# A change to a kernel

A Trainium2 kernel in raw Bass. Each change is traced through the code before it is run; then its result is given, and at the end why.

## The inputs

From the reference program:

~~~python
D_MODEL = 1024
BATCH = 1
SEQ = 256
DEPTH = 2
DEC_BATCH = 8
DEC_SEQ = 8
PAST_LEN = 2048
PAGE_SIZE = 128
N_EVEN = (DEPTH + 1) // 2
N_ODD = DEPTH // 2
NORM_EPS = 1e-6
MLA_HEADS = 8
MLA_NOPE = 64
MLA_ROPE = 32
MLA_V = 64
MLA_Q_RANK = 384
MLA_KV_RANK = 256
MLA_LAT = MLA_KV_RANK + MLA_ROPE
MLA_SCALE = (MLA_NOPE + MLA_ROPE) ** -0.5
ROPE_THETA = 10000.0
Q_BLOCK = 128
RWKV_HEADS = 8
RWKV_HEAD = 64
RWKV_DIM = RWKV_HEADS * RWKV_HEAD
RWKV_W_LORA = 64
RWKV_A_LORA = 64
RWKV_G_LORA = 128
RWKV_PROJ = 3 * RWKV_DIM + RWKV_W_LORA + RWKV_A_LORA + RWKV_G_LORA
RWKV_SPLITS = [RWKV_DIM, 2 * RWKV_DIM, 3 * RWKV_DIM, 3 * RWKV_DIM + RWKV_W_LORA, 3 * RWKV_DIM + RWKV_W_LORA + RWKV_A_LORA]
RWKV_LN_EPS = 64e-5
EVEN_IN = MLA_Q_RANK + MLA_LAT + RWKV_PROJ
EVEN_MIX = MLA_HEADS * MLA_V + RWKV_DIM
GLA_HEADS = 4
GLA_DK = 128
GLA_DV = 256
GLA_KDIM = GLA_HEADS * GLA_DK
GLA_VDIM = GLA_HEADS * GLA_DV
GLA_GATE_RANK = 16
GLA_GATE_NORM = 16.0
GLA_CHUNK = 64
D_FF = 2816
~~~

The reference program's inputs, by name, type and shape:

~~~text
x_prompt: float32 [1, 256, 1024]
x_sample: float32 [8, 8, 1024]
cache_mla: float32 [1, 160, 128, 288]
state_rwkv: float32 [1, 8, 8, 64, 64]
state_rwkv_shift: float32 [1, 8, 1792]
state_gla: float32 [1, 8, 4, 128, 256]
page_table: int32 [8, 16]
norm_mix_even: float32 [1, 1024]
norm_ffn_even: float32 [1, 1024]
w_in_even: float32 [1, 1024, 2464]
mla_q_norm: float32 [1, 384]
mla_kv_norm: float32 [1, 256]
mla_w_uq: float32 [1, 384, 768]
mla_w_uk: float32 [1, 256, 8, 64]
mla_w_uv: float32 [1, 256, 8, 64]
rwkv_mu: float32 [1, 1792]
rwkv_w0: float32 [1, 512]
rwkv_w2: float32 [1, 64, 512]
rwkv_a0: float32 [1, 512]
rwkv_a2: float32 [1, 64, 512]
rwkv_g2: float32 [1, 128, 512]
rwkv_k_k: float32 [1, 8, 64]
rwkv_k_a: float32 [1, 8, 64]
rwkv_r_k: float32 [1, 8, 64]
rwkv_ln_g: float32 [1, 8, 64]
rwkv_ln_b: float32 [1, 8, 64]
w_out_even: float32 [1, 1024, 1024]
ffn_w_gu_even: float32 [1, 1024, 5632]
ffn_w_down_even: float32 [1, 2816, 1024]
norm_mix_odd: float32 [1, 1024]
norm_ffn_odd: float32 [1, 1024]
w_in_odd: float32 [1, 1024, 3088]
gla_a2: float32 [1, 16, 512]
gla_ab: float32 [1, 512]
gla_norm: float32 [1, 4, 256]
w_out_odd: float32 [1, 1024, 1024]
moe_router: float32 [1, 1024, 8]
moe_w_gu: float32 [1, 8, 1024, 7168]
moe_w_down: float32 [1, 8, 3584, 1024]
final_norm: float32 [1024]
~~~

## The kernel

This version passes the check below. Parts that the changes do not touch are left out, as marked.

~~~python
from contextlib import ExitStack
import numpy as np
import concourse.bass as bass
from concourse import mybir
F32 = mybir.dt.float32
F32R = mybir.dt.float32r
I32 = mybir.dt.int32
ALU = mybir.AluOpType
ACT = mybir.ActivationFunctionType
AX_X = mybir.AxisListType.X
P = 128
D = 1024
DC = D // P
SEQ, NB, DS = 256, 8, 8
TOK = SEQ + NB * DS
TILES = [(0, P), (P, P), (2 * P, NB * DS)]
PAST, PAGE = 2048, 128
NPAGE = PAST // PAGE
H = 8
NOPE, ROPE, VD = 64, 32, 64
QR, KVR = 384, 256
LAT = KVR + ROPE
# ... lines 23 to 32 left out
DFF, DFE = 2816, 3584
# ... lines 34 to 105 left out
    cols, at, parts = {}, 0, []
# ... lines 107 to 114 left out
        self.sem, self.n = sem, 0
def done(eng, ins, sig):
    ins.then_inc(sig.sem, 1)
    sig.n += 1
    eng.wait_ge(sig.sem, sig.n)
    return sig.n
def model(nc, A, O):
# ... lines 122 to 124 left out
    def sem(name):
        names[0] += 1
        layer_sems.append(nc.alloc_semaphore(f"{name}_{names[0]}"))
        return layer_sems[-1]
# ... lines 129 to 137 left out
    def sbuf(scope, name, shape, dt=F32):
        names[0] += 1
        return scope.enter_context(nc.sbuf_tensor(f"{name}_{names[0]}", shape, dt))
    with ctx:
        CC, _ = constants()
        consts = sbuf(ctx, "consts", [P, sum(n for _, n in CC.values())])
        def C(name, rows=P, lo=0, hi=None):
# ... lines 145 to 182 left out
        at, r_ = 0, []
# ... lines 184 to 206 left out
        def store(eng, dst, src):
            eng.dma_start(dst, src).then_inc(stored.sem, 16)
            stored.n += 16
        def load(eng, dst, src, sig):
            eng.dma_start(dst, src).then_inc(sig.sem, 16)
# ... lines 212 to 239 left out
        def rms_steps(name, src, chunks, gain, dst, width, eps=EPS, bank=7, scratch=None):
# ... lines 241 to 265 left out
        def projection(name, w_dram, pieces, outs, src, norm=None):
            NS, NSP, NBK = 4, 3, 8
            with ExitStack() as st:
# ... lines 269 to 273 left out
                landed = [sem(f"{name}_landed{i}") for i in range(NS)]
# ... lines 275 to 280 left out
                def shape(n):
                    _, _, width, tile, _, _ = outs[n]
                    return ps[n % NBK][0:width, 0:TOK] if tile is None else ps[n % NBK][0:TILES[tile][1], 0:width]
                def take(eng, which, pieces_from, pieces_to):
                    for n, (piece, _, _, _, who, fn) in enumerate(outs):
                        if who == which and pieces_from <= piece < pieces_to:
                            eng.wait_ge(full, n + 1)
                            fn(eng, shape(n)).then_inc(taken[who], 1)
                with nc.Block() as block:
                    @block.sync
                    def _(sp):
                        w = w_dram.rearrange("(c p) n -> p c n", p=P)
                        for i, (at, n) in enumerate(pieces):
                            if i >= NS:
                                sp.wait_ge(split, i - NS + 1)
                            sp.dma_start(view(ring, i % NS, i), w[:, :, at:at + n]).then_inc(landed[i % NS], 16)
                    @block.scalar
                    def _(s):
                        if norm:
                            norm[2](s)
                        for i in range(len(pieces)):
                            if i >= NSP:
                                s.wait_ge(full, sum(o[0] <= i - NSP for o in outs))
                            s.wait_ge(landed[i % NS], 16 * (i // NS + 1))
# ... lines 305 to 341 left out
        with ExitStack() as ev:
# ... lines 343 to 348 left out
            with ExitStack() as ml:
# ... lines 350 to 353 left out
                table = sbuf(ml, "page_table", [1, NB * NPAGE], I32)
# ... lines 355 to 359 left out
                with ExitStack() as st:
                    NS, NSP, NBK = 4, 3, 6
# ... lines 362 to 374 left out
                    landed = [sem(f"proj_landed{i}") for i in range(NS)]
# ... lines 376 to 387 left out
                    with nc.Block() as block:
                        @block.sync
                        def _(sp):
                            w = A["w_in_even"][0].rearrange("(c p) n -> p c n", p=P)
                            def load_piece(i):
# ... lines 393 to 395 left out
                                sp.dma_start(piece_view(ring, i % NS, i), w[:, :, at:at + n]).then_inc(landed[i % NS], 16)
                            sp.dma_start(consts[:, 0:257], A["consts"][:, 0:257]).then_inc(ident_in, 16)
                            for t in range(2):
                                sp.dma_start(xtok[t], A["x_prompt"][0, t * P:(t + 1) * P, :]).then_inc(x_in[t], 16)
                            sp.dma_start(xtok[2][0:64, :], A["x_sample"].rearrange("b t d -> (b t) d")).then_inc(x_in[2], 16)
# ... lines 401 to 416 left out
                        def _(t):
                            t.wait_ge(ident_in, 16)
                            for g in range(6):
                                i, half = g // 2, g % 2
# ... lines 421 to 457 left out
                        def _(s):
# ... lines 459 to 463 left out
                            for g in range(0, 6, 2):
                                s.wait_ge(turned, g + 1)
                                i, half = g // 2, g % 2
# ... lines 467 to 471 left out
                            def split_hi(i):
                                if i >= NSP:
                                    s.wait_ge(full, sum(o[0] <= i - NSP for o in outs))
                                s.wait_ge(landed[i % NS], 16 * (i // NS + 1))
# ... lines 476 to 484 left out
                            for i in range(1, len(pieces)):
# ... lines 486 to 489 left out
                                if i == ROOT2_AT:
                                    s.wait_ge(sum2_full, 1)
                                    s.activation(rsq, ps[6][:, 0:TOK], ACT.Sqrt, bias=C("eps"), scale=1.0 / QR)
                                    s.activation(rskv, ps[7][:, 0:TOK], ACT.Sqrt, bias=C("eps"), scale=1.0 / KVR).then_inc(rt2_ready, 1)
                        @block.vector
                        def _(v):
                            for g in range(1, 6, 2):
                                v.wait_ge(turned, g + 1)
                                i, half = g // 2, g % 2
                                r = TILES[i][1]
                                v.tensor_copy(xT[:, 4 * half:4 * half + 4, TILES[i][0]:TILES[i][0] + r],
# ... lines 501 to 512 left out
                            def take(piece):
                                for n, (p_, _, width, dst) in enumerate(outs):
                                    if p_ == piece:
                                        v.wait_ge(full, n + 1)
                                        ins = v.tensor_tensor(dst, ps[n % NBK][0:width, 0:TOK], rstd[0:width, :], ALU.mult)
# ... lines 518 to 528 left out
                            for i in range(2, len(pieces)):
# ... lines 530 to 535 left out
                                for at, rs, dst, chunks, g in ((RSQ_AT, rsq, qcT, 3, "mla_q_norm"), (RSKV_AT, rskv, latT, 2, "mla_kv_norm")):
                                    if i == at:
                                        v.wait_ge(rt2_ready, 1)
                                        dv(v, v.reciprocal(rs, rs))
                                        for k in range(chunks):
                                            v.scalar_tensor_tensor(out=dst[:, k, :], in0=dst[:, k, :], scalar=V(g, k), in1=rs, op0=ALU.mult, op1=ALU.mult)
                            take(len(pieces) - 2)
                            take(len(pieces) - 1)
# ... lines 544 to 549 stand in the diff
                pgR = flat_hT[:, 2 * CB * NQ:2 * CB * NQ + 2 * NPAGE * ROPE].rearrange("p (b n r) -> p b n r", b=2, n=NPAGE)
                olS = mixT[:, 4:8, :].rearrange("p c t -> p (c t)")[:, 0:2 * H * 64].rearrange("p (c h q) -> p c h q", c=2, h=H)
                qsl = [qcT[:, :, :].rearrange("p c t -> p (c t)")[:, 0:512].rearrange("p (b q) -> p b q", b=NB), qhigh[:, :, :]]
                q_dram = nc.dram_tensor("q_rows_dram", [CB, 32, NB * NQ], F32).ap()
                q_in, q_in_pool = [sem(f"q_in_{x}") for x in ("first", "second")], [sem(f"q_in_pool_{x}") for x in ("even", "odd")]
# ... lines 555 to 587 stand in the diff
                         l_full, l_act, l_dve, lk_full, lk_ready, qp_ready) = (sem(x) for x in (
                             "ukt_full", "ukt_ready", "nope_full", "nope_ready", "rope_full", "rope_act", "rope_dve", "krope_full",
                             "krope_ready", "rot_full", "rot_free", "rot_cos", "qlat_full", "qlat_act", "qlat_dve", "latk_full", "latk_ready", "qp_ready"))
# ... lines 591 to 594 left out
                        top = sbuf(st, "prompt_max", [P, H, 2])
                        ntop = sbuf(st, "prompt_bias", [P, H, 2])
                        tot = sbuf(st, "prompt_sum", [P, H, 2])
                        inv = sbuf(st, "prompt_inv", [P, H, 2])
                        q_rope = sbuf(st, "q_rope", [ROPE, NB, NQ])
                        shifted = sbuf(st, "shifted", [P, TOK])
                        (p_score, p_top, p_exp, p_prob, p_turn, p_col, p_val, p_ol, p_uv, p_mix, q_turned, q_low, q_stored, table_ready, last_taken) = (
                            sem(x) for x in ("p_score", "p_top", "p_exp", "p_prob", "p_turn", "p_col", "p_val", "p_ol", "p_uv", "p_mix",
                                             "q_turned", "q_compact", "q_stored", "table_ready", "last_cols_taken"))
                        STEPS = H + 4
                        with nc.Block() as block:
                            @block.sync
# ... lines 607 to 613 stand in the diff
                                sp.wait_ge(q_low, 2)
                                for c in range(2):
                                    sp.dma_start(q_dram[4 * c:4 * c + 4].rearrange("c r q -> (c r) q"), qsl[c].rearrange("p b q -> p (b q)")).then_inc(q_stored, 16)
                                sp.wait_ge(q_turned, 2)
                                sp.dma_start(q_dram[CB - 1], q_rope[:, :, :].rearrange("p b q -> p (b q)")).then_inc(q_stored, 16)
# ... lines 619 to 624 stand in the diff
                                g.wait_ge(r_dve, 1)
                                po(g, g.tensor_tensor(qpT[:, :, :], qpe, C("cos").rearrange("p (o t) -> p o t", o=1).to_broadcast([P, 2, TOK]), ALU.mult))
                                g.wait_ge(rot_free, 2)
                                po(g, g.tensor_tensor(qpT[:, :, :], qpT[:, :, :], qsw, ALU.add))
                                g.sem_inc(qp_ready, 1)
                                g.wait_ge(l_act, H)
                                g.wait_ge(l_dve, H)
                                for c in range(2):
                                    g.tensor_copy(qsl[c].rearrange("p b (h t) -> p b h t", h=H),
                                                  qlT[:, c, :, SEQ:TOK].rearrange("p h (b t) -> p b h t", b=NB)).then_inc(q_low, 1)
# ... lines 635 to 644 left out
                            def _(t):
# ... lines 646 to 650 left out
                                for pr in range(4):
                                    for c in range(2):
                                        mm = t.transpose(ps[4 + pr // 2][:, (pr % 2) * KVR + c * P:(pr % 2) * KVR + (c + 1) * P],
# ... lines 654 to 662 left out
                                for i in range(2 * H):
# ... lines 664 to 668 left out
                                    t.matmul(ps[i % 4][:, 0:TOK], ukT[(h % 2) * 64:(h % 2) * 64 + 64, h // 2, c * P:(c + 1) * P],
                                             qnT[(h % 2) * 64:(h % 2) * 64 + 64, h // 2, :], start=True, stop=True).then_inc(l_full, 1)
# ... lines 671 to 676 left out
                                    if i == 11:
                                        t.wait_ge(kro_ready, 1)
                                        t.wait_ge(rot_free, 2)
                                        for i_, (lo, r) in enumerate(TILES):
                                            for c_ in range(2):
                                                t.transpose(ps[4 + i_][0:r, c_ * P:(c_ + 1) * P], latT[:, c_, lo:lo + r], C("ident"))
                                            t.transpose(ps[4 + i_][0:r, KVR:LAT], kroT[0:ROPE, lo:lo + r], C("ident", ROPE, 0, ROPE)).then_inc(lk_full, 1)
                                def scores(h):
                                    if h >= 3:
                                        t.wait_ge(p_exp, h - 2)
                                    for q0, k1, at in ((0, P, 0), (P, SEQ, P)):
                                        for c in range(3):
                                            rows = slice(ROPE * (h % 4), ROPE * (h % 4) + ROPE)
                                            if c < 2:
                                                t.matmul(ps[h % 3][:, at:at + k1], qlT[:, c, h, q0:q0 + P], latT[:, c, 0:k1], start=(c == 0), stop=False)
# ... lines 692 to 694 left out
                                    mm.then_inc(p_score, 1)
# ... lines 696 to 723 left out
                                t.wait_ge(l_act, H)
                                t.wait_ge(l_dve, H)
# ... lines 726 to 742 left out
                            def _(s):
                                for i in range(4):
                                    s.wait_ge(n_full, i + 1)
                                    s.activation(qnT[:, i, :], ps[i][:, 0:TOK], ACT.Copy).then_inc(n_ready, 1)
                                s.wait_ge(r_full, 1)
                                s.activation(qpe[:, 0, :], ps[6][:, 0:TOK], ACT.Copy).then_inc(r_act, 1)
                                for i in range(0, 2 * H, 2):
                                    s.wait_ge(l_full, i + 1)
                                    s.activation(qlT[:, 0, i // 2, :], ps[i % 4][:, 0:TOK], ACT.Copy).then_inc(l_act, 1)
                                for i, (lo, r) in enumerate(TILES):
                                    s.wait_ge(lk_full, i + 1)
                                    s.activation(latK[0:r, i, :], ps[4 + i][0:r, 0:LAT], ACT.Copy).then_inc(lk_ready, 1)
                                for h in range(STEPS + 1):
                                    if h < H:
# ... lines 757 to 763 left out
                                    if 0 <= h - 2 < H:
# ... lines 765 to 774 left out
                            def _(v):
                                v.wait_ge(table_in.sem, 16)
                                v.tensor_scalar(table[:, :], table[:, :], 0, A["cache_mla"].shape[1] - 1, ALU.max, ALU.min).then_inc(table_ready, 1)
# ... lines 778 to 781 left out
                                for g in range(2):
                                    last = v.tensor_copy(ukT[:, 2 * g:2 * g + 2, :], ps[4 + g][:, :].rearrange("p (a c) -> p a c", a=2))
# ... lines 784 to 790 left out
                                for i in range(1, 2 * H, 2):
                                    v.wait_ge(l_full, i + 1)
                                    v.tensor_copy(qlT[:, 1, i // 2, :], ps[i % 4][:, 0:TOK]).then_inc(l_dve, 1)
# ... lines 794 to 798 left out
                                v.tensor_copy(q_rope[:, :, :].rearrange("p b (h t) -> p b h t", h=H),
                                              ps[7][0:ROPE, :].rearrange("p (h b t) -> p b h t", h=H, b=NB)).then_inc(q_turned, 1)
                                for h in range(STEPS + 1):
                                    if 0 <= h - 4 < H:
# ... lines 803 to 807 left out
                                    if h < H:
                                        v.wait_ge(p_score, h + 1)
# ... lines 810 to 815 left out
                                    if 0 <= h - 1 < H:
                                        o = h - 1
                                        v.wait_ge(p_exp, o + 1)
                                        dv(v, v.reciprocal(inv[:, o, :], tot[:, o, :]))
# ... lines 820 to 830 stand in the diff
                    prnew = mw[0:NQ, 3 * HALF * P + 2 * NQ:3 * HALF * P + 4 * NQ].rearrange("p (b q) -> p b q", b=2)
                    orow = mixT[:, 4:8, :].rearrange("p c t -> p (c t)")[:, 2 * H * 64:2 * H * 64 + KVR]
                    small = sbuf(st, "srows", [P, 8 + 2 + 8 * NB])
# ... lines 834 to 837 left out
                    (s_full, mx_ready, ex_ready, pt_full, pt_taken, new_full, new_taken, other_full, gap_ready, part_ready, total_ready, both_full, weight_ready,
                     v_half, v_full, o_ready, ot_full, ol_ready, zeroed, pg_turned, ov_full) = (
                        sem(x) for x in ("sscore_full", "smax_ready", "sexp_ready", "probs_turned", "probs_taken", "newprobs_turned", "newprobs_taken",
                                         "other_max_full", "max_gap_ready", "part_ready", "part_total_ready", "both_totals_full", "weight_ready",
                                         "values_half", "values_full", "orow_ready", "orow_turned", "olat_ready", "newkeys_zeroed", "pages_turned", "ov_full"))
# ... lines 843 to 866 stand in the diff
                                t.wait_ge(q_in[b] if b < 2 else q_in_pool[b % 2], 64 * max(b // 2, 1))
                                if b >= 2:
                                    t.wait_ge(pg_turned, NT * (b - 1))
                                t.wait_ge(ex_ready, b)
                                for c in range(CB):
                                    for half in range(2):
                                        few = slice(HALF * half, HALF * half + HALF)
                                        for k in range(4):
                                            rows = slice(32 * k, 32 * k + 32)
                                            keys = pgT[rows, b % 2, few, 32 * c:32 * c + 32] if c < CB - 1 else pgR[rows, b % 2, few, :]
                                            t.matmul(ps[k][64 * half:64 * half + 64, 0:256].rearrange("p (i r) -> p i r", i=HALF), qrep[rows, b % 2, c, :], keys,
                                                     start=(c == 0), stop=(c == CB - 1), tile_position=(32 * k, 64 * half))
                                new = slice(SEQ + b * DS, SEQ + (b + 1) * DS)
# ... lines 880 to 883 left out
                            def turn_probs(b):
                                t.wait_ge(ex_ready, b + 1)
                                t.wait_ge(pt_taken, 2 * b)
                                for i in range(HALF):
# ... lines 888 to 896 left out
                            def turn_new(b):
                                t.wait_ge(gap_ready, b + 1)
                                t.transpose(SMALL[0:NQ, 192:192 + NQ], pad[:, b % 2, :], C("ident", NQ, 0, NQ)).then_inc(new_full, 1)
# ... lines 900 to 903 left out
                            def values(b, quads):
                                t.wait_ge(pt_taken, 2 * b + quads + 1)
                                if quads == 0:
                                    t.wait_ge(o_ready, b)
# ... lines 908 to 914 stand in the diff
                                t.wait_ge(new_taken, b + 1)
                                t.matmul(VAL[0:64, 0:KVR], prnew[:, b % 2, :], latK[0:NQ, 2, 0:KVR], start=False, stop=True).then_inc(v_full, 1)
# ... lines 917 to 952 left out
                        def _(v):
                            def maximum(b):
# ... lines 955 to 957 left out
                                dv(v, v.tensor_reduce(mx2[0:NQ, 1:2], snew, AX_X, ALU.max))
                                dv(v, v.tensor_reduce(mrow[:, b:b + 1], mx2, AX_X, ALU.max))
# ... lines 960 to 966 stand in the diff
                            for b in range(NB):
                                turns(b + 2, (0, 1))
                                if b + 1 < NB:
                                    maximum(b + 1)
                                v.wait_ge(other_full, b + 1)
                                v.scalar_tensor_tensor(out=gap[:, b:b + 1], in0=SMALL[:, 128:129], scalar=mrow[:, b:b + 1], in1=mrow[:, b:b + 1],
                                                       op0=ALU.max, op1=ALU.subtract).then_inc(gap_ready, 1)
                                turns(b + 2, (2,))
                                v.wait_ge(part_ready, b + 1)
                                v.scalar_tensor_tensor(out=total[:, b:b + 1], in0=esum[:, b, 0:1], scalar=esum[:, b, 1:2], in1=part[:, b:b + 1],
                                                       op0=ALU.add, op1=ALU.mult).then_inc(total_ready, 1)
                                turns(b + 2, (3, 4))
                                v.wait_ge(both_full, b + 1)
                                dv(v, v.reciprocal(weight[:, b:b + 1], SMALL[:, 129:130]))
                                v.tensor_tensor(weight[:, b:b + 1], weight[:, b:b + 1], part[:, b:b + 1], ALU.mult).then_inc(weight_ready, 1)
                            v.wait_ge(ov_full, 1)
                            dv(v, v.tensor_copy(mixT[:, 0:4, SEQ:TOK], ps[4][:, 0:256].rearrange("p (g t) -> p g t", g=4)))
                        @block.scalar
                        def _(s):
                            def exponentials(b):
                                s.wait_ge(mx_ready, b + 1)
                                s.wait_ge(pt_full, 2 * b)
                                s.wait_ge(zeroed, b + 1)
                                s.activation(Prow.rearrange("p (i k r) -> p k i r", i=HALF, k=4), BIG.rearrange("p k (i r) -> p k i r", i=HALF), ACT.Exp,
                                             bias=bias[:, b:b + 1], scale=SCALE, accum_out=esum[:, b, 0:1])
                                s.activation(pad[:, b % 2, b * DS:(b + 1) * DS], snew, ACT.Exp, bias=bias[0:NQ, b:b + 1], scale=SCALE,
                                             accum_out=esum[0:NQ, b, 1:2]).then_inc(ex_ready, 1)
                            def out_row(b):
                                s.wait_ge(weight_ready, b + 1)
                                s.wait_ge(v_full, b + 1)
                                s.activation(orow, VAL[:, 0:KVR], ACT.Copy, scale=weight[:, b:b + 1]).then_inc(o_ready, 1)
                            def out_cols(b):
                                s.wait_ge(ot_full, b + 1)
                                s.activation(olS[:, :, :, b * DS:(b + 1) * DS], SMALL[:, 0:2 * NQ].rearrange("p (c h q) -> p c h q", c=2, h=H), ACT.Copy)\
                                 .then_inc(ol_ready, 1)
                            exponentials(0)
                            for b in range(NB):
# ... lines 1004 to 1012 left out
                                s.wait_ge(new_full, b + 1)
# ... lines 1014 to 1021 left out
            with ExitStack() as rk:
# ... lines 1023 to 1032 left out
                with ExitStack() as st:
# ... lines 1034 to 1047 left out
                    (sh_full, lr_full, lr_ready, mixed, st_full, st_free, tg_ready, lo_full, lo_act, sq_ready,
                     kk_full, kk_var, kk_root, rn_ready, rx_ready, bc_full, kk_ready, ex_in, ex_out, bo_ready, bo_full, b_ready, k_ready, bks_ready, bonus_ready,
                     v_full, v_taken, row_full, row_act, ar_ready) = (sem(x) for x in (
# ... lines 1051 to 1069 left out
                    with nc.Block() as block:
# ... lines 1071 to 1187 left out
                        def _(s):
# ... lines 1189 to 1191 left out
                            for n in range(8):
                                s.wait_ge(lo_full, n + 1)
                                c = n % 4
                                dst, bias = (t3, "rwkv_w0") if n < 4 else (t5, "rwkv_a0")
                                s.activation(dst[:, c, :], ps[c][:, 0:TOK], ACT.Sigmoid, bias=V(bias, c)).then_inc(lo_act, 1)
# ... lines 1197 to 1199 left out
                            for i in range(3):
                                s.wait_ge(v_full, i + 1)
# ... lines 1202 to 1223 left out
                        def _(t):
# ... lines 1225 to 1249 left out
                            for i, (lo, r) in enumerate(TILES):
# ... lines 1251 to 1255 left out
                                mm.then_inc(v_full, 1)
# ... lines 1257 to 1333 left out
                with ExitStack() as st:
# ... lines 1335 to 1358 left out
                    def four(bank, at):
# ... lines 1360 to 1482 left out
                    def _(v):
# ... lines 1484 to 1489 left out
                        def advance(c):
# ... lines 1491 to 1493 left out
                            v.tensor_tensor(ST[:, c + 1, :, :], Q[:, c, :, :], four(7, 0), ALU.add).then_inc(s_sum, 1)
                            v.wait_ge(s_sum, c)
                            v.tensor_tensor(ST[:, c + 1, :, :], ST[:, c + 1, :, :], decayed(c), ALU.mult).then_inc(s_ready, 1)
                        def y_add(c):
                            v.wait_ge(y_full, 1 if c == 1 else NCH - 1)
                            v.tensor_tensor(yv[:, :, chunk(c)], yv[:, :, chunk(c)], four(2 + c // 2, 256 * (c % 2)), ALU.add).then_inc(y_added, 1)
# ... lines 1500 to 1526 left out
                        v.tensor_tensor(ST[:, 1, :, :], four(Q_BANK[0], 0), decayed(0), ALU.mult).then_inc(s_ready, 1)
                        v.tensor_copy(yv[:, :, chunk(0)], four(Q_BANK[0], 256)).then_inc(q_dve, 1)
# ... lines 1529 to 1538 left out
                        v.tensor_copy(yv[:, :, chunk(2)], four(Q_BANK[2], 256)).then_inc(q_dve, 1)
# ... lines 1540 to 1542 left out
                        v.tensor_tensor(yv[:, :, SEQ:TOK], SY[:, :, 1, :], four(5, 0), ALU.add).then_inc(y2_ready, 1)
# ... lines 1544 to 1551 left out
                    def _(s):
# ... lines 1553 to 1562 left out
                        for c in (1, 3):
                            s.wait_ge(q_full, c // 2 + 1)
                            s.activation(Q[:, c, :, :], four(Q_BANK[c], 0), ACT.Copy)
                            s.activation(yv[:, :, chunk(c)], four(Q_BANK[c], 256), ACT.Copy).then_inc(q_act, 1)
# ... lines 1567 to 1574 left out
        with ExitStack() as od:
            FC, GU, KG, HALF = DFF // P, DFF // 256, DC // 2, 2048
# ... lines 1577 to 1606 left out
            with ExitStack() as st:
                NS, NSP = 4, 3
# ... lines 1609 to 1631 left out
                landed = [sem(f"landed{n}") for n in range(NS)]
# ... lines 1633 to 1641 left out
                def consumed(i):
                    if i < GU0:
                        return full, 2 * (i + 1)
                    if i < ODD0:
                        half = 0 if i < DN0 else dn[i - DN0][0]
# ... lines 1647 to 1659 left out
                with seam:
                    @block.sync
                    def _(sp):
# ... lines 1663 to 1668 left out
                        for i in range(PIECES):
# ... lines 1670 to 1679 left out
                            dst = ring[:, i % NS, 0:size(i)]
                            if i < GU0:
                                sp.dma_start(dst.rearrange("p (c n) -> p c n", c=DC), w_out[:, :, 256 * i:256 * (i + 1)]).then_inc(landed[i % NS], 16)
                            elif i < DN0:
                                g, half = divmod(i - GU0, 2)
                                for a in range(2):
                                    sp.dma_start(dst.rearrange("p (c a n) -> p c a n", c=KG, a=2)[:, :, a, :],
                                                 w_gu[:, KG * half:KG * (half + 1), a, g * 256:(g + 1) * 256]).then_inc(landed[i % NS], 16)
                            elif i < ODD0:
                                half, k, n = dn[i - DN0]
                                sp.dma_start(dst.rearrange("p (c n) -> p c n", c=n), w_dn[:, k:k + n, 512 * half:512 * (half + 1)]).then_inc(landed[i % NS], 16)
                            else:
                                at, n = odd[i - ODD0]
                                sp.dma_start(dst.rearrange("p (c n) -> p c n", c=DC), w_odd[:, :, at:at + n]).then_inc(landed[i % NS], 16)
                            if i == ODD0 + 3:
                                sp.wait_ge(dn_full, 8)
                                sp.dma_start(ga2, A["gla_a2"][0]).then_inc(ga_in, 16)
# ... lines 1697 to 1700 left out
                    def _(t):
# ... lines 1702 to 1739 left out
                        for i in range(GU0, DN0):
                            g, half = divmod(i - GU0, 2)
# ... lines 1742 to 1759 left out
                        for i in range(DN0, ODD0):
                            half, k0, n = dn[i - DN0]
# ... lines 1762 to 1775 left out
                        for n, (piece, at, width, tile, _) in enumerate(outs):
# ... lines 1777 to 1793 left out
                            if 0 <= wave < 4:
                                pair, quad = divmod(wave, 2)
# ... lines 1796 to 1833 left out
                    def _(s):
                        def split_hi(i):
                            if i >= NSP:
                                s.wait_ge(*consumed(i - NSP))
                            s.wait_ge(landed[i % NS], 16 * sum(landings[i % NS:i + 1:NS]))
# ... lines 1839 to 1910 left out
                    def _(v):
# ... lines 1912 to 1930 left out
                        def chain(wave):
                            pair, quad = divmod(wave, 2)
# ... lines 1933 to 2109 left out
            with ExitStack() as st:
                NS, NSP = 4, 3
# ... lines 2112 to 2125 left out
                landed = [sem(f"out_landed{n}") for n in range(NS)]
# ... lines 2127 to 2149 left out
                with nc.Block() as block:
                    @block.sync
                    def _(sp):
                        w_out = A["w_out_odd"][0].rearrange("(c p) n -> p c n", p=P)
                        for i in range(DC):
                            if i >= NS:
                                sp.wait_ge(split, i - NS + 1)
                            sp.dma_start(ring2[:, i % NS, :].rearrange("p (c n) -> p c n", c=DC), w_out[:, :, P * i:P * (i + 1)]).then_inc(landed[i % NS], 16)
                            if i == NS - 1:
                                sp.dma_start(wr, A["moe_router"][0].rearrange("(c p) e -> p c e", p=P)).then_inc(wr_in, 16)
# ... lines 2160 to 2176 left out
                        sp.dma_start(gain_row[:, :], A["final_norm"].rearrange("(o d) -> o d", o=1).to_broadcast([P, D])).then_inc(gain_in, 16)
                        def y_store(job):
                            for y in range(4):
# ... lines 2180 to 2182 left out
                                else:
                                    sp.dma_start(y_jobs[bass.ds(job, 1), :, :, 256 * y:256 * (y + 1)].rearrange("j r s d -> (j r) s d"), src).then_inc(y_out, 16)
# ... lines 2185 to 2204 left out
                        for i, (lo, r) in enumerate(TILES):
                            sp.wait_ge(f_out, i + 1)
                            dst = (O["y_prompt"][0, lo:lo + r, :] if i < 2 else O["y_sample"].rearrange("b t d -> (b t) d"))
# ... lines 2208 to 2210 left out
                    def _(g):
                        for lo in range((STATIC - 1) * CAP, (STATIC + 7) * CAP, SEQ):
                            n = min(SEQ, (STATIC + 7) * CAP - lo)
                            g.dma_start(y_dram[lo:lo + n, :], A["x_prompt"][0, 0:n, :]).then_inc(finite, 16)
                        for i in range(3):
                            g.wait_ge(rows_out[i], 16)
                        def fetch_job(j, base):
# ... lines 2218 to 2222 left out
                            for s_ in range(SG):
                                g.indirect_dma_start(x_rows[:, s_, :], None, x_quarters[:, :], bass.IndirectOffsetOnAxis(x_index[:, s_:s_ + 1], 0)).then_inc(x_landed[s_], 16)
# ... lines 2225 to 2228 left out
                        def first_rows():
                            for i, (lo, r) in enumerate(TILES):
                                g.indirect_dma_start(y_first[i][0:r, :], None, y_dram[:, :], bass.IndirectOffsetOnAxis(y_index[0:r, i, 0:1], 0)).then_inc(first_in, 16)
# ... lines 2232 to 2243 left out
                        for i, (lo, r) in enumerate(TILES):
                            g.indirect_dma_start(y_last[0:r, i, :], None, y_dram[:, :], bass.IndirectOffsetOnAxis(y_index[0:r, i, 1:2], 0)).then_inc(last_in[i], 16)
                    @block.tensor
                    def _(t):
# ... lines 2248 to 2332 left out
                        def rows(n):
# ... lines 2334 to 2437 left out
                    def _(s):
                        def split_hi(i):
                            if i >= NSP:
                                s.wait_ge(full, i - NSP + 1)
                            s.wait_ge(landed[i % NS], 16 * (i // NS + 1))
# ... lines 2443 to 2528 left out
                    def _(v):
# ... lines 2530 to 2669 left out
                        def row_numbers():
                            here, at, two = (hrow[:, lo:lo + 3 * n].rearrange("p (i j) -> p i j", i=3) for lo, n in ((768, MAXJOB), (832, MAXJOB), (896, 2)))
                            for rows, tiles in ((P, slice(0, 2)), (64, slice(2, 3))):
# ... lines 2673 to 2681 left out
                                v.tensor_scalar(y_index[0:rows, tiles, :], two_, 0.0, None, ALU.add).then_inc(index_ready, 1)
# ... lines 2683 to 2764 left out
def kernel(**inputs):
# ... lines 2766 to 2768 left out
    arrays, A, O = {}, {}, {}
    for name, a in list(inputs.items()) + [("consts", constants()[1])]:
        a = np.ascontiguousarray(a)
        arrays[f"in_{name}"] = a
        A[name] = nc.dram_tensor(f"in_{name}", a.shape, mybir.dt.from_np(a.dtype), kind="ExternalInput").ap()
    for name, shape in _OUTS:
        O[name] = nc.dram_tensor(f"out_{name}", shape, F32, kind="ExternalOutput").ap()
# ... lines 2776 to 2778 left out
~~~

## The check

Each version is built for the chip and then run in the instruction-level simulator with its race detector on. The run must end, and the outputs must be finite and agree with the reference within bounds. A version can fail by a data race, a semaphore race, a deadlock, NaN or inf, wrong values, a read of memory that it has not written, or a refusal by the build. The simulator fills memory that was never written with NaN and refuses most reads of bytes that still belong to an earlier tile.

## Change 1, to the kernel above

~~~diff
--- before.py
+++ after.py
@@ -544,6 +544,7 @@
                 pages01 = sbuf(ml, "pages01", [P, 2, NPAGE, LAT])
                 pgT = sbuf(ml, "pgT", [P, 2, NPAGE, KVR])
                 page_in = [[sem(f"page_in{b}_{q}") for q in range(4)] for b in range(4)]
+                page_in_pool = [sem(f"page_in_pool{b}") for b in range(4)]
                 flat_hT = hT[:, :, :].rearrange("p c t -> p (c t)")
                 NQ, CB = H * DS, LAT // 32
                 qrep = flat_hT[:, 0:2 * CB * NQ].rearrange("p (b c q) -> p b c q", b=2, c=CB)
@@ -555,33 +556,42 @@
                 def load_queries(eng, b, landed):
                     for g in range(4):
                         eng.dma_start(qrep[32 * g:32 * g + 32, b % 2, :, :], q_dram[:, :, NQ * b:NQ * (b + 1)].rearrange("c r q -> r c q")).then_inc(landed, 16)
-                def page_rows(b, quads):
+                def page_rows(b, quads, engine=mybir.EngineType.SP):
                     rows = {}
                     for quad in quads:
                         at = b * NPAGE + 4 * quad
                         _, rows[quad] = nc.values_load_multi_w_load_instructions(
-                            table[0:1, at:at + 4], engines=(mybir.EngineType.SP,), min_val=0, max_val=A["cache_mla"].shape[1] - 1,
+                            table[0:1, at:at + 4], engines=(engine,), min_val=0, max_val=A["cache_mla"].shape[1] - 1,
                             skip_runtime_bounds_check_because="VectorE has clamped the table to the pool")
                     return rows
-                def load_pages(sp, b, dst, rows):
+                HALF = NPAGE // 2
+                def load_pages(eng, b, rows, landed=None):
                     for quad in rows:
                         for n in range(4):
-                            sp.dma_start(dst[:, 4 * quad + n, :], A["cache_mla"][0, bass.ds(rows[quad][n], 1)].rearrange("o p c -> (o p) c"))\
-                              .then_inc(page_in[b % 4][quad], 16)
-                QUADS, NT = (0, 2, 1, 3), 5
-                def turn(v, b, pages, e):
-                    quad = QUADS[min(e, 3)]
-                    v.wait_ge(page_in[b % 4][quad], 64 * (b // 4 + 1))
-                    if e < 4:
-                        four = slice(4 * quad, 4 * quad + 4)
-                        return v.transpose(pgT[:, b % 2, four, :], pages[:, four, 0:KVR])
-                    return v.transpose(pgR[:, b % 2, :, :], pages[:, :, KVR:LAT])
+                            eng.dma_start(pages[b % 4][quad // 2][:, 4 * (quad % 2) + n, :], A["cache_mla"][0, bass.ds(rows[quad][n], 1)].rearrange("o p c -> (o p) c"))\
+                               .then_inc(landed or page_in[b % 4][quad], 16)
+                QUADS, NT = (0, 2, 1, 3), 6
+                TURNS = ((0, False), (2, False), (1, False), (1, True), (3, False), (3, True))
+                def turn(v, b, e):
+                    quad, rope = TURNS[e]
+                    if quad == 3 and b >= 4:
+                        v.wait_ge(page_in_pool[b % 4], 64)
+                    else:
+                        v.wait_ge(page_in[b % 4][quad], 64 * (b // 4 + 1))
+                    half = pages[b % 4][quad // 2]
+                    if rope:
+                        return v.transpose(pgR[:, b % 2, HALF * (quad // 2):HALF * (quad // 2) + HALF, :], half[:, :, KVR:LAT])
+                    return v.transpose(pgT[:, b % 2, 4 * quad:4 * quad + 4, :], half[:, 4 * (quad % 2):4 * (quad % 2) + 4, 0:KVR])
                 with ExitStack() as qs:
                     qlT = sbuf(qs, "qlT", [P, 2, H, TOK])
-                    qpT = sbuf(qs, "qpT", [P, 2, TOK])
+                    pages3 = sbuf(qs, "pages3_low", [P, HALF, LAT])
+                    pages = [[pages01[:, b, 0:HALF, :], pages01[:, b, HALF:NPAGE, :]] for b in range(2)]
+                    pages += [[qlT[:, c, :, 0:LAT] for c in range(2)], [pages3[:, :, :], None]]
                     with ExitStack() as st:
-                        qnT = sbuf(st, "qnT", [P, 4, TOK])
-                        ukT = sbuf(st, "ukT", [P, 4, KVR])
+                        qpT = sbuf(st, "qpT", [P, 2, TOK])
+                        flat3 = pages3[:, :, :].rearrange("p n c -> p (n c)")
+                        qnT = flat3[:, 0:4 * TOK].rearrange("p (c t) -> p c t", c=4)
+                        ukT = flat3[:, 4 * TOK:4 * TOK + 4 * KVR].rearrange("p (a k) -> p a k", a=4)
                         ksw = sbuf(st, "ksw", [P, TOK])
                         qpe, qsw = hT[:, 0:2, :], mixT[:, 0:2, :]
                         (ukt_full, ukt_ready, n_full, n_ready, r_full, r_act, r_dve, k_full, kro_ready, rot_full, rot_free, cos_ready,
@@ -607,7 +617,7 @@
                             def _(sp):
                                 sp.wait_ge(table_ready, 1)
                                 for b in range(2):
-                                    load_pages(sp, b, pages01[:, b], page_rows(b, QUADS))
+                                    load_pages(sp, b, page_rows(b, QUADS))
                                 sp.wait_ge(lk_ready, 3)
                                 store(sp, O["new_mla_prompt"][0, 0].rearrange("(t p) c -> p t c", p=P), latK[:, 0:2, :])
                                 store(sp, O["new_mla_sample"][0].rearrange("b t c -> (b t) c"), latK[0:64, 2, :])
@@ -619,6 +629,14 @@
                                 sp.wait_ge(q_stored, 48)
                                 for b in range(2):
                                     load_queries(sp, b, q_in[b])
+                                sp.wait_ge(l_full, 2 * H)
+                                load_pages(sp, 3, page_rows(3, (0, 1)))
+                                low = page_rows(2, (0, 2))
+                                sp.wait_ge(p_score, H // 2)
+                                load_pages(sp, 2, low)
+                                high = page_rows(2, (1, 3))
+                                sp.wait_ge(p_score, H)
+                                load_pages(sp, 2, high)
                             @block.gpsimd
                             def _(g):
                                 g.wait_ge(r_act, 1)
@@ -820,11 +838,10 @@
                                         v.tensor_scalar(prow[:, o % NPR, 0:P], prow[:, o % NPR, 0:P], inv[:, o, 0:1], None, ALU.mult)
                                         v.tensor_scalar(prow[:, o % NPR, P:384], prow[:, o % NPR, P:384], inv[:, o, 1:2], None, ALU.mult).then_inc(p_prob, 1)
                                     if h < 2 * NT:
-                                        turn(v, h // NT, pages01[:, h // NT], h % NT)
+                                        turn(v, h // NT, h % NT)
                 with ExitStack() as st:
-                    pages23 = sbuf(st, "pages23", [P, 2, NPAGE, LAT])
-                    pages = [pages01[:, 0], pages01[:, 1], pages23[:, 0], pages23[:, 1]]
-                    HALF = NPAGE // 2
+                    pages3_high = sbuf(st, "pages3_high", [P, HALF, LAT])
+                    pages[3][1] = pages3_high[:, :, :]
                     Prow = mw[:, 0:HALF * P]
                     pad = mw[0:NQ, HALF * P:HALF * P + 2 * NQ].rearrange("p (b k) -> p b k", b=2)
                     pr = mw[:, HALF * P + 2 * NQ:3 * HALF * P + 2 * NQ].rearrange("p (b i q) -> p b i q", b=2, i=HALF)
@@ -843,24 +860,29 @@
                     with nc.Block() as block:
                         @block.sync
                         def _(sp):
-                            for b in range(2, NB):
-                                rows = page_rows(b, QUADS)
-                                if b >= 4:
-                                    sp.wait_ge(v_half, b - 3)
-                                load_pages(sp, b, pages[b % 4], {q: rows[q] for q in QUADS[0:2]})
-                                if b >= 4:
-                                    sp.wait_ge(v_full, b - 3)
-                                load_pages(sp, b, pages[b % 4], {q: rows[q] for q in QUADS[2:4]})
+                            load_pages(sp, 3, page_rows(3, (2, 3)))
+                            for b in range(4, NB):
+                                rows = page_rows(b, (0, 2, 1))
+                                sp.wait_ge(v_half, b - 3)
+                                load_pages(sp, b, {q: rows[q] for q in (0, 2)})
+                                sp.wait_ge(v_full, b - 3)
+                                load_pages(sp, b, {1: rows[1]})
                             sp.wait_ge(stored.sem, stored.n)
                         @block.gpsimd
                         def _(g):
+                            g.memset(pad[:, 0, :], 0.0).then_inc(zeroed, 1)
                             for b in range(NB):
-                                if b >= 2:
-                                    g.wait_ge(new_full, b - 1)
-                                g.memset(pad[:, b % 2, :], 0.0).then_inc(zeroed, 1)
+                                if b + 1 < NB:
+                                    if b:
+                                        g.wait_ge(new_full, b)
+                                    g.memset(pad[:, (b + 1) % 2, :], 0.0).then_inc(zeroed, 1)
                                 if b + 2 < NB:
                                     g.wait_ge(s_full, b + 1)
                                     load_queries(g, b + 2, q_in_pool[b % 2])
+                                if 4 <= b + 3 < NB:
+                                    rows = page_rows(b + 3, (3,), mybir.EngineType.Pool)
+                                    g.wait_ge(v_full, b)
+                                    load_pages(g, b + 3, rows, page_in_pool[(b + 3) % 4])
                         @block.tensor
                         def _(t):
                             def scores(b):
@@ -908,7 +930,7 @@
                                 for i in range(4 * quads, 4 * quads + 4):
                                     for half in range(2):
                                         mm = t.matmul(VAL[64 * half:64 * half + 64, 0:KVR], pr[:, b % 2, i, NQ * half:NQ * half + NQ],
-                                                      pages[b % 4][:, HALF * half + i, 0:KVR], start=(i == 0), stop=(half == 1 and i == HALF - 1))
+                                                      pages[b % 4][half][:, i, 0:KVR], start=(i == 0), stop=(half == 1 and i == HALF - 1))
                                 if quads == 0:
                                     mm.then_inc(v_half, 1)
                             def new_values(b):
@@ -960,7 +982,7 @@
                                 v.tensor_scalar(bias[:, b:b + 1], mrow[:, b:b + 1], -SCALE, None, ALU.mult).then_inc(mx_ready, 1)
                             def turns(b, es):
                                 for e in es if b < NB else ():
-                                    turn(v, b, pages[b % 4], e).then_inc(pg_turned, 1)
+                                    turn(v, b, e).then_inc(pg_turned, 1)
                             v.memset(mx2[:, 1:2], -3.0e38)
                             dv(v, v.memset(esum[:, :, :], 0.0))
                             maximum(0)
~~~

### Trace

1. Hunks in order.
 - Hunk 1 adds the four semaphores `page_in_pool`.
 - Hunk 2 gives `page_rows` an engine and makes `pages` a table of halves. NT goes from 5 to 6, with `TURNS` of six entries. `qlT` (in `qs`) doubles as page slot 2, and `pages3_low` (in `qs`) as the low half of slot 3. `qnT` and `ukT` become views of `pages3_low`, and `qpT` moves to `st`.
 - Hunk 3 changes the call form of the first loads.
 - Hunk 4 makes SP load batch 3 quads 0,1 and batch 2 quads 0,2,1,3 during the prompt block.
 - Hunk 5 changes the `turn` call and replaces `pages23` with `pages3_high` in the later `st`.
 - Hunk 6 splits the loads of batches 4 to 7: SP takes quads 0,2,1 and Pool takes quad 3. Zeroing of `pad` moves one batch ahead.
 - Hunk 7 re-indexes the values matmul.
 - Hunk 8 re-indexes `turns`.

2. Sizes of the views. `pages3_low` holds 8*288 = 2304 words. `qnT` takes 4*320 = 1280 and `ukT` takes 4*256 = 1024, which sums to 2304 exactly. `qlT[:, c, :, 0:LAT]` has 8 rows of 288 inside rows of 320, so it is in bounds.

3. Does batch 3's early load hit live `qnT` or `ukT`? SP waits `l_full` at 2*H = 16. The printed loop does 16 matmuls, each reading both and each with `.then_inc(l_full, 1)`. The writers of those views precede these matmuls through `n_ready` and `ukt_ready`. The printed readers end there.

4. Does batch 2's early load hit live `qlT`? Quads 0 and 2 write rows h = 0..3 of both c after `p_score` 4, so heads 0..3 are scored. Quads 1 and 3 write h = 4..7 after `p_score` 8. Columns 256..287 hold sample queries, which Pool copies with `q_low`; SP passed `sp.wait_ge(q_low, 2)` earlier in its stream. The reads behind `t.wait_ge(l_act, H)` stand partly in left-out lines; the printed ones are covered.

5. Prompt turns. `h < 2 * NT` gives h = 0..11, and STEPS + 1 = 13 trips exist. Batch 0 takes e = 0..5 and batch 1 takes e = 0..5. Rope e=3 reads quads 0 and 1, both already waited for; e=5 reads quads 2 and 3, likewise. Both batches are complete.

6. How long do `qlT` and `pages3_low` live? `with ExitStack() as qs:` stands at indent 16, and so does the sample stage's `with ExitStack() as st:`. Its body `pages3_high = sbuf(st, ...)` is at 20. So `qs` has closed before the sample stage starts. `sbuf` enters `nc.sbuf_tensor` into the scope, and leaving that scope frees the bytes. `pages[2]` and `pages[3][0]` are therefore access patterns onto freed memory, while their contents are still needed.

7. Which allocation lands there? `pages3_high` is the first made after `qs` closes, 8*288*4 = 9216 B per partition. In scoped allocation the first free bytes after `pgT` are those where `qlT` began (20480 B). Its first 9216 B are c=0, rows h = 0..6 and part of row 7, at 1280 B each. Those are pages 0..7 of batch 2, already loaded or landing. `small` and whatever left-out lines allocate follow on the rest.

8. Is anything ordering the two users? The sample SP stream opens with `load_pages(sp, 3, page_rows(3, (2, 3)))`, writing `pages3_high` with no wait before it. Batch 2's DMAs, issued at the end of the prompt block on the same queue, signal only `page_in[2][quad]`, on which SP never waits. The Trainium skill's DMA page says two DMAs on one queue are not ordered without a wait on the completion semaphore. On the read side, `turn(v, 2, 0)` waits for `page_in[2][0]` at 64 and reads `qlT` rows 0..3, while batch 3's quads 2,3 write the same bytes under `page_in[3][2]` and `page_in[3][3]`. Write against write and write against read are both unordered.

9. Semaphores of quad 3. For b >= 4 it waits `page_in_pool[b % 4]` at 64; slots 0..3 serve batches 4..7, one use each with four increments of 16. `page_in[..][3]` is used once, and the others reach 128 on their second use. Consistent.

10. Pool stream. Trip 1: b+3 = 4, waits `v_full` 1, loads slot 0 quad 3. Trip 4 loads batch 7 after `v_full` 4. `zeroed` reaches b+2 within trip b, ahead of `exponentials(b+1)`, and `new_full` b guards the pad slot of batch b-1. No cycle from this move.

11. Does NT = 6 match the sample turns? The loop still has `turns(b + 2, (0, 1))`, `turns(b + 2, (2,))` and `turns(b + 2, (3, 4))`: five increments per batch, and e = 5 is never issued. Tensor waits `pg_turned` at `NT * (b - 1)`.
 - b=2 needs 6: five from batch 2, then batch 3's first turn; met at 7 before `maximum(2)`.
 - b=3 needs 12: after vector trip 1 there are 10, and `turns(4, (0, 1))` gives 12; met.
 - b=4 needs 18: after trip 2 there are 15, and `turns(5, (0, 1))` gives 17. Vector then enters `maximum(4)`, which needs scores(4), while scores(4) needs 18.
 That is a certain hang, and before it `pgR` high half for batches 2 and 3 still holds batches 0 and 1.

12. Values matmul: `pages[b % 4][half][:, i, 0:KVR]` with i 0..7 matches the old `HALF * half + i`.

13. Weighing. Two faults stand. The hang at scores(4) is sure from printed counts, but it comes late in the sample stage. The overlap of `pages3_high` with `qlT` depends on freed bytes being reused, which scoped allocation gives, and it is met at the first sample DMA and batch 2's first turn, well before batch 4. With the race detector on, the forecast is a data race first, with the deadlock as the outcome if those bytes do not overlap.

Verdict before the run: it fails with a data race (chance of passing: 2 in 100).

### Result

The version failed with a data race.

~~~text
RaceCondition: Single-core race (core 0)
WRITE(srows_145) without proper synchronization with prior op WRITE(qlT_101) that updates page_in2_1_86 to 64, but this WRITE only waited on page_in2_1_86 >= 0. The prior op is SDMA packets on HWDGE queue of SP (qSPDynamicHW) engines 0,1,2,3,4,5,6,7,8,9,10,11,12,13,14,15 (#88 on engine 0).
Prior Instruction I-1244 :  SP DMACopy out=[dt.float32@qlT_101_set+2240:[[5120, 128], [1, 288]], R64[SP_bcreg0_lo:SP_bcreg0_hi]] in=[dt.float32@in_cache_mla_set:R[SP_tmp_1242][[288, 128], [1, 288]], R64[SP_bcreg0_lo:SP_bcreg0_hi]] queue=qSPDynamicHW mode=Copy oob_is_err=True cce_op=AluOpType.bypass single_packet=False ant_dge_precooked=True  update:S[page_in2_1_86]+=16
Current Instruction I-3505 : DVE Memset out=[dt.float32@srows_145_set+9:[[74, 128], [1, 1]]] mode=Const constant=4284592614 
~~~

## Trying a fix

Steps 6 to 8 found it: srows_145, the -3.0e38 memset of mx2, lands in freed qlT_101 at page 7 (2240 = 7*320), whose DMA signals page_in2_1_86. Both page buffers must outlive qs. Step 11's missing sixth turn needs mending too.

~~~diff
--- before.py
+++ after.py
@@ -584,6 +584,6 @@
                     return v.transpose(pgT[:, b % 2, 4 * quad:4 * quad + 4, :], half[:, 4 * (quad % 2):4 * (quad % 2) + 4, 0:KVR])
                 with ExitStack() as qs:
-                    qlT = sbuf(qs, "qlT", [P, 2, H, TOK])
-                    pages3 = sbuf(qs, "pages3_low", [P, HALF, LAT])
+                    qlT = sbuf(ml, "qlT", [P, 2, H, TOK])
+                    pages3 = sbuf(ml, "pages3_low", [P, HALF, LAT])
                     pages = [[pages01[:, b, 0:HALF, :], pages01[:, b, HALF:NPAGE, :]] for b in range(2)]
                     pages += [[qlT[:, c, :, 0:LAT] for c in range(2)], [pages3[:, :, :], None]]
@@ -998,5 +998,5 @@
                                 v.scalar_tensor_tensor(out=total[:, b:b + 1], in0=esum[:, b, 0:1], scalar=esum[:, b, 1:2], in1=part[:, b:b + 1],
                                                        op0=ALU.add, op1=ALU.mult).then_inc(total_ready, 1)
-                                turns(b + 2, (3, 4))
+                                turns(b + 2, (3, 4, 5))
                                 v.wait_ge(both_full, b + 1)
                                 dv(v, v.reciprocal(weight[:, b:b + 1], SMALL[:, 129:130]))
~~~

In ml, qlT and pages3_low keep their bytes through the sample stage. Pages there take 20480 + 9216 + 9216 = 38912 bytes per partition, 2048 more than pages23 took, so the build may run short. Six turns per batch now match NT, meeting every 6 * (b - 1) wait one vector trip early. Left-out readers of qlT remain a risk, though the prompt block ran without a reported race. A pass is likely. Chance of passing: 85 in 100.

The patched version passed the check.

The run confirms that both edits together pass; it was not run on a chip. The fault is cured with no wait added and no overlap given up. The price is 2048 bytes more page space per partition in the sample stage than `pages23` took before change 1, which the build accepted. Nesting that stage inside `qs` would also keep the bytes. Neither hunk was tested alone, so the need for the sixth turn rests on step 11's count.

## Why change 1 failed

The rule comes from the code: leaving a scope ends its tensors, whatever access patterns `pages` still holds. Before the change, `qlT` held nothing the sample stage read, and that stage allocated `pages23` in its own scope.

A chip would be harmed. Even with the DMA landed, `srows` and `pages3_high` overwrite batch 2's pages before their last reads. Not run.

The second fault, found by count and not by a run, has its own rule: a wait at `NT * (b - 1)` needs `NT` increments for each batch.

The trace in hindsight. Steps 6 to 8 decided it. The result confirms the address reuse that step 7 inferred, and step 7 also placed `small` behind `pages3_high`.

Step 13 expected the overlap to be met at the first sample DMA and batch 2's first turn. The reported access is instead a DVE memset, which no step names. The overlap at that DMA follows from the same layout, but the message does not report it.

Step 11 recounts correctly: 15 after trip 2, 17 before `maximum(4)`, 18 needed. No run showed that hang, and the patched version, which issues six turns per batch, does not meet it. Step 4 leaned partly on left-out lines.

To carry over. When a change reuses a scoped buffer for data that a later stage reads, compare the scope that allocates it with the last use, and see which tensors are allocated after that scope closes. When it raises a per-batch count such as `NT`, recount every loop that issues the increments.
